# A change to a kernel

A Trainium2 kernel in raw Bass. Each change is traced through the code before it is run; then its result is given, and at the end why.

## The inputs

From the reference program:

~~~python
D_MODEL = 1024
BATCH = 1
SEQ = 1024
DEPTH = 2
N_META = 16
HEAD_DIM = 64
N_Q_HEADS = 16
N_KV_HEADS = 4
Q_PER_KV = N_Q_HEADS // N_KV_HEADS
D_ATTN = N_Q_HEADS * HEAD_DIM
D_KV = N_KV_HEADS * HEAD_DIM
WINDOW = 128
BLOCK = 128
ROPE_THETA = 10000.0
ATTN_SCALE = HEAD_DIM ** -0.5
NEG_INF = -1e30
D_SSM = D_MODEL // 2
SSM_GROUP = 16
N_SSM_GROUPS = D_SSM // SSM_GROUP
SSM_STATE = 64
DT_MIN = 1e-3
DT_MAX = 1e-1
D_FF = 4 * D_MODEL
RMS_EPS = 1e-6
D_IN = D_SSM + D_ATTN + 2 * D_KV + 2 * D_MODEL
kernel_name = "hybrid_s5_swa_sink_gated_block"
_drawn_inputs = setup_inputs
def setup_inputs(seed: int = 0) -> dict:
    key = jax.random.key(seed)
    ks = jax.random.split(key, 24)
    f32 = jnp.float32
    def nrm(k, shape, std):
        return std * jax.random.normal(k, shape, f32)
    G, N, C = N_SSM_GROUPS, SSM_STATE, SSM_GROUP
    a_im_init = math.pi * jnp.arange(N, dtype=f32)[None, None, :]
    return {
        "x": nrm(ks[0], (BATCH, SEQ, D_MODEL), 1.0),
        "meta_tokens": nrm(ks[1], (N_META, D_MODEL), 1.0),
        "norm_mix_pre": 1.0 + nrm(ks[2], (DEPTH, D_MODEL), 0.02),
        "norm_mix_post": 1.0 + nrm(ks[3], (DEPTH, D_MODEL), 0.02),
        "norm_mlp_pre": 1.0 + nrm(ks[4], (DEPTH, D_MODEL), 0.02),
        "norm_mlp_post": 1.0 + nrm(ks[5], (DEPTH, D_MODEL), 0.02),
        "w_in": nrm(ks[6], (DEPTH, D_MODEL, D_IN), D_MODEL ** -0.5),
        "ssm_a_re": -0.5 + nrm(ks[7], (DEPTH, G, N), 0.01),
        "ssm_a_im": a_im_init + nrm(ks[8], (DEPTH, G, N), 0.01),
        "ssm_log_dt": jax.random.uniform(ks[9], (DEPTH, G), f32, math.log(DT_MIN), math.log(DT_MAX)),
        "ssm_b_re": nrm(ks[10], (DEPTH, G, N, C), (2.0 * C) ** -0.5),
        "ssm_b_im": nrm(ks[11], (DEPTH, G, N, C), (2.0 * C) ** -0.5),
        "ssm_c_re": nrm(ks[12], (DEPTH, G, C, N), 0.5),
        "ssm_c_im": nrm(ks[13], (DEPTH, G, C, N), 0.5),
        "ssm_d": nrm(ks[14], (DEPTH, G, C), 1.0),
        "w_glu": nrm(ks[15], (DEPTH, D_SSM, D_SSM), D_SSM ** -0.5),
        "b_glu": nrm(ks[16], (DEPTH, D_SSM), 0.01),
        "attn_sinks": nrm(ks[17], (DEPTH, N_Q_HEADS), 0.5),
        "w_o_ssm": nrm(ks[18], (DEPTH, D_SSM, D_MODEL), D_SSM ** -0.5),
        "w_o_attn": nrm(ks[19], (DEPTH, D_ATTN, D_MODEL), D_ATTN ** -0.5),
        "w_out": nrm(ks[20], (DEPTH, D_MODEL, D_MODEL), D_MODEL ** -0.5),
        "w_up": nrm(ks[21], (DEPTH, D_MODEL, D_FF), D_MODEL ** -0.5),
        "w_down": nrm(ks[22], (DEPTH, D_FF, D_MODEL), D_FF ** -0.5),
    }
def setup_inputs(seed=0):
    import zlib
    import numpy as np
    out = dict(_drawn_inputs(seed))
    spreads = {}
    factors = {'norm_mix_post': 3.07,
     'norm_mlp_pre': 8.975,
     'norm_mlp_post': 9.74,
     'ssm_a_re': 64.0,
     'b_glu': 8.0,
     'attn_sinks': 8.0}
    for name, (base, spread) in spreads.items():
        noise = np.random.default_rng([zlib.crc32(name.encode()), seed]).standard_normal(out[name].shape)
        drawn = base * np.exp(spread * noise) if base else spread * noise
        out[name] = __import__('jax').numpy.asarray(drawn.astype(out[name].dtype))
    for name, factor in factors.items():
        out[name] = (out[name] * factor).astype(out[name].dtype)
    return out
~~~

## The kernel

This version passes the check below. Parts that the changes do not touch are left out, as marked.

~~~python
from contextlib import ExitStack
import numpy as np
import concourse.bass as bass
from concourse import mybir
P = 128
D = 1024
SEQ = 1024
NMETA = 16
DEPTH = 2
KD = D // P
L = SEQ + NMETA
NC3 = 3
CW = 348
LP = NC3 * CW
NBLK = SEQ // P
NH = 16
NKV = 4
HD = 64
# ... lines 19 to 30 left out
KEYS = 288
KOFF = 144
NEG = -1e30
S_U, S_Q, S_K, S_V, S_G = 0, 4, 12, 14, 16
S_OA, S_GLU, S_OS, S_OUT, S_FF = 32, 40, 44, 52, 60
STRIPS = 124
A_PER, B_PER = 75, 55
A_INIT, B_INIT = 4, 4
# ... lines 39 to 43 left out
ds = bass.ds
# ... lines 45 to 59 left out
A_PRE1, A_VT, A_POST1, B_PRE2, A_POST2 = 0, 9, 41, 22, 74
def build(nc, x, meta, norms, w_in, a_re, a_im, log_dt, b_re, b_im, c_re, c_im, d_skip, w_glu, b_glu, sinks,
          w_o_ssm, w_o_attn, w_out, w_up, w_down, cos_t, sin_t, mask_t, mask0_t, ident_t, out):
    with ExitStack() as ctx:
# ... lines 64 to 66 left out
        TL = KD * LP
        HH, HL = at("h_hi", [P, KD, LP], 0, F32R), at("h_lo", [P, KD, LP], TL, F32R)
# ... lines 69 to 78 left out
        sink = at("sink", [P, DEPTH, NH], M0 + 328)
        mask0 = at("mask0", [P, NMETA], M0 + 360)
        bgluh = at("bgluh", [P, DEPTH, 4], M0 + 376)
        stat = at("att_stat", [P, 6, NH], M0 + 384)
        M1 = M0 + 480
        MT = at("m_tiles", [P, 4, LP], M1)
        s_sb = at("s_sb", [P, 4, KEYS], M1)
# ... lines 86 to 91 stand in the diff
        P8s = at("p8_s", [P, RUN + 1, NP, 2], M1 + 3776)
        FB = at("f_b", [P, NP, 2], M1 + 4224)
        FBs = at("f_bs", [P, NP, 2], M1 + 4256)
        BB = at("b_bar", [P, 4, 2, CG], M1 + 4288)
        T1p = at("pool_t1", [P, P], M1 + 4416)
        T2p = at("pool_t2", [P, P], M1 + 4544)
        pm_sb = at("pm_sb", [P, 4, 32], M1 + 4672)
        assert M0 + 480 + 4800 <= (nc.sbuf_usable_end - base) // 4 - 8, (M1 + 4672, nc.sbuf_usable_end - base)
        QY = at("qy", [P, KD, LP], 2 * TL)
# ... lines 101 to 121 left out
        kst = at("kst", [P, NKV, KEYS], R2 + 4896)
# ... lines 123 to 129 left out
        vt = [at("v_feat0", [P, LP], R1 + 6320), at("v_feat1", [P, LP], M1)]
        XT = at("x_tok", [P, NBLK + 1, D], 0)
        OT = at("o_tok", [P, 2, D], 0)
        PA = ctx.enter_context(nc.psum_tensor("ps_a", [P, 3, 512], F32))
        PB = ctx.enter_context(nc.psum_tensor("ps_b", [P, 3, 512], F32))
        PC = ctx.enter_context(nc.psum_tensor("ps_c", [P, 2, 512], F32))
        PS = [PB[:, 0, :], PB[:, 1, :]]
        PT = [PB[:, 2, :], PC[:, 0, :]]
# ... lines 138 to 145 left out
        def sem(name):
            return ctx.enter_context(nc.semaphore(name))
# ... lines 148 to 152 left out
        strip_done = sem("strip_done")
        free_a = sem("free_a")
        free_b = sem("free_b")
# ... lines 156 to 177 left out
        v_tr = sem("v_tr")
        stage_qk = sem("stage_qk")
# ... lines 180 to 189 left out
        m0_done = [sem(f"meta_{k}") for k in ("scores", "max", "exp", "p", "tr", "pt", "pv", "y")]
# ... lines 191 to 208 left out
        ys_ready = sem("ys_ready")
        ge = [sem(f"gelu_{i}") for i in range(4)]
        z_ready = sem("z_ready")
        gate_loaded = [sem("gate_loaded0"), sem("gate_loaded1")]
# ... lines 213 to 221 left out
        passed = sem("passed")
# ... lines 223 to 236 left out
        def v3(t):
            return t.rearrange("p (c w) -> p c w", c=NC3)
        def pset(s):
            return PA if a_use(s) is not None else PB
        @block.sync
        def _(sp):
            sp.dma_start(ident[:, :], ident_t).then_inc(const_loaded, 16)
            sp.dma_start(XT[0:NMETA, 0, :], meta).then_inc(xtok_loaded, 16)
# ... lines 245 to 251 left out
            sp.dma_start(mask0[0:NMETA, :], mask0_t).then_inc(const_loaded, 16)
            sp.wait_ge(w_split, 1)
            sp.dma_start(WRAW[:, 0, :, :], W["w_in"][0:D, 0:P].rearrange("(k p) c -> p k c", p=P)).then_inc(w_loaded[0], 16)
            with sp.Fori(0, DEPTH) as l:
                S = l * STRIPS
                def strip(s, par, rows, row0, col0, ks):
                    sp.wait_ge(w_split, s + 1)
                    sp.sem_inc(passed, 1)
                    sp.dma_start(WRAW[:, par, 0:ks, :],
                                 rows[ds(row0, ks * P), ds(col0, P)].rearrange("(k p) c -> p k c", p=P)
                                 ).then_inc(w_loaded[par], 16)
# ... lines 263 to 286 left out
                sp.sem_inc(passed, 1)
                coef_loads(l * NB)
                def attention_loads(i, last=False):
# ... lines 290 to 293 left out
                    sp.sem_inc(passed, 1)
# ... lines 295 to 299 left out
                    sp.sem_inc(passed, 1)
# ... lines 301 to 316 left out
                def x_old(t, strips_done, j):
                    sp.wait_ge(strip_done, S + strips_done + 2)
                    sp.wait_ge(x_stored, 16 * ((1 + j) * KD + 16 * l))
                    sp.sem_inc(passed, 1)
# ... lines 321 to 341 left out
        def _(pe):
            pe.sem_inc(strip_done, 2)
            pe.sem_inc(sq_used, 2)
            pe.sem_inc(tr_done, 1)
            pe.wait_ge(const_loaded, 16 * 14)
            pe.wait_ge(xtok_loaded, 16 * (NBLK + 1))
            for k in range(KD):
# ... lines 349 to 352 left out
                pe.transpose(ps[:, 2, 0:NMETA], XT[0:NMETA, 0, k * P:(k + 1) * P],
                             ident[0:NMETA, 0:NMETA]).then_inc(init_tr, 1)
# ... lines 355 to 361 left out
            pe.wait_ge(free_a, A_INIT + 1)
            pre_stats(0)
            with pe.Fori(0, DEPTH) as l:
                S, A, B = l * STRIPS, l * A_PER + A_INIT, l * B_PER + B_INIT
                def post_stats(a, n):
                    pe.wait_ge(free_a, A + a + 1)
                    pe.wait_ge(mix_acc, l * 16 + n + 1)
                    for c in range(NC3):
                        mm = pe.matmul(PA[:, c, 0:CW], ones[:, :], MT[:, 0, c * CW:(c + 1) * CW], start=True, stop=True)
                    mm.then_inc(stat_done, 1)
                def ksteps(ps, par, ks, rh, rl, k0, total, waits=None):
                    for k in ks:
                        if waits:
                            waits(k)
                        for t, (w, r) in enumerate(((WHI, rh), (WHI, rl), (WLO, rh))):
                            for c in range(NC3):
                                mm = pe.matmul(ps[:, c, 0:CW], w[:, par, k, :], r[:, k0 + k, c * CW:(c + 1) * CW],
                                               start=(k == 0 and t == 0), stop=(k == total - 1 and t == 2))
                    return mm
                def take(s_static, s, i2):
                    pe.wait_ge(w_split, S + s + 3)
                    if a_use(s_static) is not None:
                        pe.wait_ge(free_a, A + a_use(s_static) + i2 + 1)
# ... lines 385 to 398 stand in the diff
                        pe.transpose(PA[:, n // 4, (n % 4) * P:(n % 4 + 1) * P],
# ... lines 400 to 421 stand in the diff
                for kv in range(NKV):
                    for g in range(2):
                        mm = pe.matmul(PO[HD * g:HD * g + HD, kv * 32:kv * 32 + 32], vmeta[0:NMETA, kv * HD:(kv + 1) * HD],
                                       ptm[0:NMETA, kv, g, :, :], start=True, stop=True)
                mm.then_inc(m0_done[6], 1)
                def scores(un, kv, n, ev=None):
                    if kv == 0:
                        pe.wait_ge(stage_qk, l * 9 + 2 + n)
                    if ev is not None:
                        pe.wait_ge(*ev)
                    for g in range(4):
                        hb = HD * (g % 2)
                        pe.wait_ge(stt_done, 4 * un + g + 1)
                        pe.matmul(PS[g % 2][:, 0:KEYS], qst[hb:hb + HD, 2 * kv + g // 2, :], kst[hb:hb + HD, kv, :],
# ... lines 436 to 455 left out
                def banks_free(un):
# ... lines 457 to 459 left out
                    pe.sem_inc(passed, 1)
# ... lines 461 to 491 left out
                def s5_c(b):
                    pe.wait_ge(s5_scan, b + 1)
                    pe.wait_ge(toe_loaded, 128 * (b + 1))
                    pe.sem_inc(passed, 1)
                    for g in range(8):
                        p, gb = g // 2, NS * (g % 2)
                        o = BK4[2 * (g % 2) + p // 2][:, (p % 2) * NCH:(p % 2 + 1) * NCH]
                        pe.matmul(o, Mtoe[:, g, :], Uch[:, g, :], start=True, stop=False)
                        for ri in range(2):
# ... lines 501 to 508 stand in the diff
                        kv = u8 % NKV
                        un = l * 32 + 8 * i + u8
                        ev = {0: (s5_ev, 3 * b + 1), 3: (s5_ev, 3 * b + 2), 4: (s5_ev, 3 * b + 3)}
                        if not first:
                            ev[1] = (s5_out_ev, b)
                        scores(un, kv, 2 * i + u8 // NKV, ev.get(u8 - 1))
                        gi = u8 // 2
                        if u8 % 2 == 0:
                            pe.wait_ge(w_split, S + S_G + gi + 4 * i + 3)
                            pe.wait_ge(free_a, A + a_use(S_G) + gi + 4 * i + 1)
                            ksteps(PA, gi % 2, range(0, 4), HH, HL, 0, KD)
                        else:
                            ksteps(PA, gi % 2, range(4, 8), HH, HL, 0, KD).then_inc(strip_done, 1)
                        if u8 == 0:
                            s5_a0(b, un)
                        elif u8 == 1 and not first:
                            banks_free(un)
                            s5_c(b - 1)
                        elif u8 == 3:
                            s5_a(b, un)
                        elif u8 == 4:
# ... lines 530 to 541 stand in the diff
                s5_c(l * NB + NB - 1)
                take(S_OA + 2, S_OA + 2, 0)
                ksteps(PA, 0, range(KD), HH, HL, 0, KD).then_inc(strip_done, 1)
                pe.wait_ge(s5_out_ev, NB * (l + 1))
                take(S_OA + 3, S_OA + 3, 0)
                ksteps(PB, 1, range(KD), HH, HL, 0, KD).then_inc(strip_done, 1)
                strips(S_OA + 4, 4, KD, HH, HL)
                zl = BL[:, 4:8, :]
                strips(S_GLU, 4, 4, BL, zl, waits=lambda k: pe.wait_ge(z_ready, l * 4 + k + 1))
                strips(S_OS, 8, 4, XR, XR[:, 4:8, :], waits=lambda k: pe.wait_ge(z2_ready, l * 4 + k + 1))
                strips(S_OUT, 8, KD, BH, BL, waits=lambda k: pe.wait_ge(mg_ready, l * KD + k + 1))
                post_stats(A_POST1, 8)
                take(S_FF, S_FF, 0)
                pe.wait_ge(free_b, B + B_PRE2 + 1)
                for k in range(KD):
                    pe.wait_ge(h_ready, l * 16 + 8 + k + 1)
                    mm = ksteps(PA, 0, [k], HH, HL, 0, KD)
                    if k == KD - 1:
                        mm.then_inc(strip_done, 1)
# ... lines 561 to 565 left out
                def quarter(q, first=False):
                    if first:
                        take(S_FF + 1, S_FF + 1, 0)
                        ksteps(PB, 1, range(KD), HH, HL, 0, KD).then_inc(strip_done, 1)
# ... lines 570 to 572 left out
                    strips(S_FF + 8, 8, KD, BH, BL, extra=q,
                           waits=lambda k: pe.wait_ge(hid_ready, l * 32 + q * 8 + k + 2))
# ... lines 575 to 578 left out
                pe.wait_ge(free_a, A + A_PER + 1)
                pre_stats(l * 16 + 16)
            A, B = DEPTH * A_PER + A_INIT, DEPTH * B_PER + B_INIT
# ... lines 582 to 590 left out
        def _(act):
            for k in range(2):
                act.sem_inc(u_stored[k], 16)
            act.sem_inc(g_stored, 16)
            def w_high(s, par, ks=KD):
                s2 = s[1]
                act.wait_ge(w_loaded[par], 16 * (s2 + 1))
                act.wait_ge(strip_done, s[0] + 1)
                act.activation(WHI[:, par, 0:ks, :], WRAW[:, par, 0:ks, :], ACT.Copy).then_inc(w_hi, 1)
# ... lines 600 to 603 left out
            for k in range(KD):
# ... lines 605 to 607 left out
                act.activation(X[:, k, 0:NMETA], ps[:, 2, 0:NMETA], ACT.Copy).then_inc(fr, 1)
# ... lines 609 to 616 left out
            with act.Fori(0, DEPTH) as l:
                S, S2 = l * STRIPS, l * (STRIPS // 2)
                A, B = l * A_PER + A_INIT, l * B_PER + B_INIT
                def nxt(s, i, ks=KD):
                    w_high((S + s + 1 + 2 * i, S2 + (s + 1) // 2 + i), (s + 1) % 2, ks)
                def freed(s):
                    return free_a if a_use(s) is not None else free_b
                def rsqrt0(sums, n, ps):
                    act.wait_ge(sums, n)
                    act.activation(v3(ny[:, :]), ps[:, :, 0:CW], ACT.Ln, scale=1.0 / D, bias=EPS).then_inc(ln_done, 1)
                    act.drain()
                    act.activation(ny[:, :], ny[:, :], ACT.Exp, scale=-0.5).then_inc(rs0_done, 1)
                rsqrt0(sq_used, l * 16 + KD + 2, PA)
                for k in range(KD):
                    act.wait_ge(hx_ready, l * 8 + k + 1)
                    act.activation(HH[:, k, :], nx[:, k % 2, :], ACT.Copy).then_inc(hx_hi, 1)
                with act.Fori(0, 2) as i:
                    for par in range(2):
                        nxt(S_U + par, i)
                        act.wait_ge(strip_done, S + S_U + par + 2 * i + 3)
                        act.activation(v3(ut[:, :]), pset(par)[:, :, 0:CW], ACT.Copy).then_inc(freed(par), 1)
                        act.drain()
                        act.wait_ge(u_stored[par], 16 * (2 * l + i) + 16)
                        act.activation(ust[:, par, :, :], ut[:, 0:L].rearrange("p (j t) -> p t j", t=CT),
                                       ACT.Copy).then_inc(u_copied, 1)
# ... lines 642 to 648 left out
                with act.Fori(0, 5) as i:
                    for par in range(2):
                        nxt(S_Q + par, i)
                        act.wait_ge(strip_done, S + S_Q + par + 2 * i + 3)
                        act.wait_ge(rope_done, l * 10 + 2 * i + par + 1)
                        for qd in range(4):
                            o, r = 32 * qd, 32 * (qd ^ 1)
                            act.activation(v3(rot[o:o + 32, :]), pset(par)[r:r + 32, :, 0:CW], ACT.Copy).then_inc(rot_ready, 1)
                act.wait_ge(pool_init, l * 5 + 6)
                act.wait_ge(rope_done, l * 10 + 11)
                for sh in range(2):
                    for dh in range(2):
                        mm = act.activation(kst[HD * dh:HD * dh + HD, sh::2, 0:NMETA],
                                            kbuf[HD * sh:HD * sh + HD, :, 0:NMETA], ACT.Copy)
                mm.then_inc(stage_qk, 1)
                def stage(n):
                    act.activation(qst[:, :, :], QY[:, :, ds(NMETA + n * P, P)], ACT.Copy)
                    for sh in range(2):
                        for dh in range(2):
                            mm = act.activation(kst[HD * dh:HD * dh + HD, sh::2, 32:KEYS],
                                                kbuf[HD * sh:HD * sh + HD, :, ds(NMETA + n * P, 2 * P)], ACT.Copy)
# ... lines 670 to 695 stand in the diff
                    act.wait_ge(s5_out, b + 1)
                    for p in (2, 3, 0, 1):
                        g0 = 4 * (p % 2) + p // 2
                        mm = act.activation(Uch[:, g0:g0 + 3:2, :], BK4[p][:, 0:2 * NCH].rearrange(
                            "p (a b) -> p a b", a=2), ACT.Copy)
# ... lines 701 to 705 left out
                def attention(i, first=False, last=False):
                    b = l * NB + i
                    for u8 in range(8):
                        kv = u8 % NKV
                        un = l * 32 + 8 * i + u8
# ... lines 711 to 714 left out
                        act.activation(stat[:, 5, 0:4], stat[:, 4, 0:4], ACT.Exp).then_inc(exp_done, 1)
# ... lines 716 to 721 left out
                        else:
                            act.wait_ge(strip_done, S + S_G + gi + 4 * i + 3)
                            act.wait_ge(g_stored, 16 * (l * 16 + 4 * i + gi) + 16)
                            act.activation(v3(gst[:, :]), PA[:, :, 0:CW], ACT.Tanh, scale=0.5).then_inc(free_a, 1)
                            act.wait_ge(free_a, A + a_use(S_G) + gi + 4 * i + 2)
# ... lines 727 to 738 left out
                        elif u8 == 3:
# ... lines 740 to 743 left out
                            act.activation(Min[:, :, :, :].rearrange("q p r w -> q (p r w)").rearrange("q (c w) -> q c w", c=2),
                                           PB[:, 0:2, :], ACT.Copy).then_inc(s5_ev, 1)
# ... lines 746 to 763 left out
                act.wait_ge(strip_done, S + 31 + 3)
                for k in range(KD):
                    act.wait_ge(y_out, l * 32 + 30 + k // 2)
                    act.activation(HH[:, k, :], QY[:, k, :], ACT.Copy).then_inc(ys_hi, 1)
                for par in range(2):
                    nxt(S_OA + par, 0)
                s5_outputs(NB - 1)
                def gelu(i):
                    act.wait_ge(yr_loaded, 64 * (l + 1))
                    act.activation(MT[:, 2, 0:L].rearrange("p (j t) -> p j t", t=CT),
                                   X[:, ds(i, 1), 0:L].rearrange("p o (t j) -> p (o j) t", t=CT), ACT.Square).then_inc(ge[0], 1)
                    act.wait_ge(ge[2], l * 4 + i + 1)
# ... lines 776 to 811 stand in the diff
                    act.activation(HH[:, k, :], X[:, k, :], ACT.Identity,
                                   scale=gains[:, ds(l, 1), 2, k:k + 1].rearrange("p a b -> p (a b)")).then_inc(hx_hi, 1)
                    square(k, l * 16 + 8)
                    act.dma_start(xd[k], X[:, k, :]).then_inc(x_stored, 16)
                rsqrt0(sq_used, l * 16 + 8 + KD + 2, PB)
                def up_strip(q, par, i):
                    act.wait_ge(relu_done, l * 32 + q * 8 + 2 * i + par + 1)
                    act.wait_ge(hid_ready, l * 32 + q * 8 + 2 * i + par + 1)
                    act.activation(MT[:, 3, :], MT[:, 2, :], ACT.Square)
                    act.drain()
                    act.activation(BH[:, ds(2 * i + par, 1), :], MT[:, 3:4, :], ACT.Copy).then_inc(ev_hi, 1)
                def mlp(q, first=False, last=False):
                    if first:
                        up_strip(0, 0, 0)
                        nxt(S_FF + 1, 0)
# ... lines 827 to 831 left out
                    with act.Fori(0, 4) as i:
                        for par in range(2):
                            nxt(S_FF + 8 + par, i + 8 * q)
                            if last:
                                t = 2 * i + par
                                if par == 0:
                                    act.wait_ge(free_a, A + a_use(S_FF + 8) + 8 * q + i + 2)
                                else:
                                    act.wait_ge(free_b, B + b_use(S_FF + 9) + 8 * q + i + 2)
                                act.wait_ge(mix_acc, l * 16 + 8 + t + 1)
                                act.activation(MT[:, 1:2, :], X[:, ds(t, 1), :], ACT.Square).then_inc(mix_sq, 1)
# ... lines 843 to 851 left out
            for n in range(NBLK):
# ... lines 853 to 856 left out
                act.activation(OT[:, n % 2, :].rearrange("p (c w) -> p c w", c=2), ps[:, 0:2, :], ACT.Copy).then_inc(fr, 1)
# ... lines 858 to 867 left out
        def _(dve):
            dve.sem_inc(w_split, 2)
            dve.sem_inc(free_a, 1)
            dve.sem_inc(free_b, 1)
            dve.sem_inc(rope_done, 1)
            dve.sem_inc(stt_done, 2)
            dve.sem_inc(y_out, 1)
            dve.sem_inc(hid_ready, 1)
            dve.sem_inc(pv_done, 1)
            def w_low(s, par, ks=KD):
                dve.wait_ge(w_hi, s + 1)
                dve.tensor_tensor(WLO[:, par, 0:ks, :], WRAW[:, par, 0:ks, :], WHI[:, par, 0:ks, :].bitcast(F32),
                                  ALU.subtract).then_inc(w_split, 1)
# ... lines 881 to 885 left out
            with dve.Fori(0, DEPTH) as l:
                S = l * STRIPS
                A, B = l * A_PER + A_INIT, l * B_PER + B_INIT
                def freed(s):
                    return free_a if a_use(s) is not None else free_b
                def rsqrt(ps, freed, r, rstd):
                    dve.wait_ge(ln_done, l * 4 + r + 1)
                    dve.tensor_scalar(v3(nv[:, :]), ps[:, :, 0:CW], 1.0 / D, EPS, ALU.mult, ALU.add).then_inc(freed, 1)
# ... lines 894 to 928 left out
                dve.sem_inc(passed, 1)
                def rope(par, i, s0, tile, dst):
                    w_low(S + s0 + par + 1 + 2 * i, (par + 1) % 2)
                    dve.drain()
                    dve.wait_ge(rot_ready, 4 * (l * 10 + tile + 1))
                    dve.tensor_tensor(v3(rt1[:, :]), pset(par)[:, :, 0:CW], v3(cosb[:, :]), ALU.mult).then_inc(freed(par), 1)
                    dve.tensor_tensor(rt2[:, :], rot[:, :], sinb[:, :], ALU.mult)
                    dve.drain()
                    for o, c0, c1 in dst:
                        mm = dve.tensor_tensor(o, rt1[:, c0:c1], rt2[:, c0:c1], ALU.add)
                    mm.then_inc(rope_done, 1)
                with dve.Fori(0, 4) as i:
                    for par in range(2):
                        rope(par, i, S_Q, 2 * i + par, [(QY[:, ds(2 * i + par, 1), :].rearrange("p o w -> p (o w)"), 0, LP)])
# ... lines 943 to 957 stand in the diff
                dve.tensor_reduce(st0[0], pflat, AX.X, ALU.max)
                dve.drain()
                dve.tensor_tensor(st0[1], st0[0], sk0, ALU.max)
                dve.drain()
                dve.tensor_tensor(pflat, pflat, st0[1].unsqueeze(2).to_broadcast([NMETA, NH, NMETA]), ALU.subtract)
                dve.tensor_tensor(st0[4], sk0, st0[1], ALU.subtract).then_inc(m0_done[1], 1)
                dve.wait_ge(m0_done[2], l + 1)
                dve.tensor_reduce(st0[3], pflat, AX.X, ALU.add)
                dve.drain()
                dve.tensor_tensor(st0[0], st0[3], st0[5], ALU.add)
                dve.drain()
# ... lines 969 to 974 stand in the diff
                    dve.wait_ge(pv_done, un + 2)
                    dve.tensor_copy(QY[:, 2 * kv:2 * kv + 2, ds(NMETA + n * P, P)],
                                    PO[:, 0:256].rearrange("p (a b) -> p a b", a=2)).then_inc(y_out, 1)
                def attention(i, first=False):
                    for u8 in range(8):
                        kv = u8 % NKV
                        un = l * 32 + 8 * i + u8
                        mask = mask_cur if u8 < 4 else mask_rest
                        dve.wait_ge(tr_done, un + 1)
                        for g in range(4):
                            dve.wait_ge(scores_done, 4 * un + g + 1)
                            dve.scalar_tensor_tensor(out=s_sb[:, g, :], in0=PS[g % 2][:, 0:KEYS], scalar=SCALE,
                                                     in1=mask[:, :], op0=ALU.mult, op1=ALU.add).then_inc(stt_done, 1)
                        dve.drain()
                        dve.tensor_reduce(stat[:, 0, 0:4], s_sb[:, :, :], AX.X, ALU.max)
# ... lines 990 to 994 left out
                        dve.tensor_tensor(stat[:, 4, 0:4], sk, stat[:, 1, 0:4], ALU.subtract).then_inc(m_ready, 1)
# ... lines 996 to 1005 left out
                        dve.tensor_tensor(pm_sb[:, :, :], s_sb[:, :, 0:32],
                                          stat[:, 1, 0:4].unsqueeze(2).to_broadcast([P, 4, 32]), ALU.mult)
                        for g in range(4):
                            mm = dve.tensor_scalar(s_sb[:, g, 32:KEYS], s_sb[:, g, 32:KEYS], stat[:, 1, g:g + 1], None, ALU.mult)
                        mm.then_inc(p_ready, 1)
                        if not (first and u8 == 0):
                            y_store(un - 1, (kv - 1) % NKV, 2 * i + (u8 - 1) // NKV)
                        dve.wait_ge(tr_done, un + 2)
                        dve.tensor_copy(pt_sb[:, 1, :, :], PT[1].rearrange("p (a b) -> p a b", a=4)).then_inc(pt_dve, 1)
                attention(0, first=True)
                with dve.Fori(1, NB) as i:
                    attention(i)
                y_store(l * 32 + 31, NKV - 1, NBLK - 1)
# ... lines 1019 to 1033 stand in the diff
                    tk = lambda t: t.rearrange("p (j t) -> p j t", t=CT)
                    dve.wait_ge(ge[0], l * 4 + i + 1)
                    dve.tensor_scalar(MT[:, 2, 0:L], MT[:, 2, 0:L], 0.044715, 1.0, ALU.mult, ALU.add)
                    dve.drain()
                    dve.tensor_tensor(tk(MT[:, 2, 0:L]), tk(MT[:, 2, 0:L]), yr, ALU.mult).then_inc(ge[2], 1)
                    dve.wait_ge(ge[3], l * 4 + i + 1)
                    dve.scalar_tensor_tensor(out=xz, in0=tk(MT[:, 3, 0:L]), scalar=1.0, in1=yr,
# ... lines 1041 to 1081 stand in the diff
                    t = 2 * i + par
                    dve.wait_ge(strip_done, S + S_FF + t + 16 * q + 3)
                    dve.scalar_tensor_tensor(out=v3(MT[:, 2, :]), in0=pset(par)[:, :, 0:CW], scalar=0.0,
                                             in1=v3(MT[:, 0, :]), op0=ALU.max, op1=ALU.mult).then_inc(relu_done, 1)
                    dve.drain()
                    dve.sem_inc(freed(par), 1)
                    dve.wait_ge(ev_hi, l * EVH + 16 + q * 8 + t + 1)
                    split_low(BL[:, ds(t, 1), :], MT[:, 3:4, :], BH[:, ds(t, 1), :], 1.0, hid_ready)
                def mlp(q, first=False):
                    if first:
                        up_strip(0, 0, 0)
                        w_low(S + S_FF + 2, 0)
                        up_strip(0, 1, 0)
                    with dve.Fori(int(first), 4) as i:
# ... lines 1096 to 1099 left out
                    dve.sem_inc(passed, 1)
                    with dve.Fori(0, 4) as i:
                        for par in range(2):
                            t = 2 * i + par
                            w_low(S + S_FF + 8 + par + 1 + 2 * i + 16 * q, (par + 1) % 2)
                            dve.wait_ge(strip_done, S + S_FF + 8 + t + 16 * q + 3)
                            xt = X[:, ds(t, 1), :].rearrange("p o (c w) -> p (o c) w", c=NC3)
                            dve.tensor_tensor(xt, xt, pset(par)[:, :, 0:CW], ALU.add).then_inc(freed(par), 1)
# ... lines 1108 to 1112 left out
        def _(pool):
            def await_(s, v):
                pool.wait_ge(s, v)
                pool.sem_inc(passed, 1)
            pool.sem_inc(mix_acc, 1)
            pool.sem_inc(x_ready, 1)
            pool.sem_inc(y_stored, 128)
# ... lines 1120 to 1122 left out
            pool.sem_inc(pool_init, 1)
# ... lines 1124 to 1130 left out
            with pool.Fori(0, DEPTH) as l:
                await_(h_ready, l * 16 + 8)
                await_(x_stored, 16 * (KD + 16 * l))
                pool.memset(kbuf[:, :, NMETA:KOFF], 0.0).then_inc(pool_init, 1)
                pool.memset(kst[:, :, :], 0.0).then_inc(pool_init, 1)
# ... lines 1136 to 1167 left out
                pool.sem_inc(s5_e[0], 1)
# ... lines 1169 to 1243 left out
                def input_matrices(i):
# ... lines 1245 to 1253 left out
                    pool.sem_inc(s5_min, 1)
                def batch(i):
# ... lines 1256 to 1263 left out
                    pool.sem_inc(s5_w, 1)
# ... lines 1265 to 1269 left out
                    tt(Gs[0:CG, :, 0:CG], Gs[0:CG, :, 0:CG], tg, ALU.add).then_inc(s5_g, 1)
# ... lines 1271 to 1296 left out
                    pool.sem_inc(s5_scan, 1)
# ... lines 1298 to 1303 left out
                def gate(t, par):
                    pool.dma_start(MT[:, par:par + 1, :], gd[ds(t, 1), :, :].rearrange("o p w -> p o w")).then_inc(gate_loaded[par], 16)
                A, B = l * A_PER + A_INIT, l * B_PER + B_INIT
# ... lines 1307 to 1313 left out
                with pool.Fori(1, 4) as i:
                    for par in range(2):
                        await_(free_a if par == 0 else free_b,
                                     (A + a_use(S_OA) if par == 0 else B + b_use(S_OA + 1)) + i + 1)
                        gate(8 + 2 * i + par, par)
                for par in range(2):
                    await_(free_a if par == 0 else free_b,
                                 (A + a_use(S_OA) if par == 0 else B + b_use(S_OA + 1)) + 4 + 1)
                    gate(par, par)
                with pool.Fori(1, 4) as i:
                    for par in range(2):
                        await_(free_a if par == 0 else free_b,
# ... lines 1326 to 1328 left out
                for j in range(2):
# ... lines 1330 to 1337 left out
                    with pool.Fori(0, KD) as t:
                        await_(mix_sq, l * 16 + 8 * j + t + 1)
                        tt(MT[:, 0, :], MT[:, 0, :], MT[:, 1, :], ALU.add).then_inc(mix_acc, 1)
                        pool.drain()
                    for k in range(KD):
                        await_(xo_loaded, 16 * (l * 16 + j * 8 + k + 1))
                        await_(post_scaled, l * 16 + j * 8 + k + 1)
                        tt(X[:, k, :], X[:, k, :], XO[:, k, :], ALU.add).then_inc(x_ready, 1)
# ... lines 1346 to 1381 left out
~~~

## The check

Each version is built for the chip and then run in the instruction-level simulator with its race detector on. The run must end, and the outputs must be finite and agree with the reference within bounds. A version can fail by a data race, a semaphore race, a deadlock, NaN or inf, wrong values, a read of memory that it has not written, or a refusal by the build. The simulator fills memory that was never written with NaN and refuses most reads of bytes that still belong to an earlier tile.

## Change 1, to the kernel above

~~~diff
--- before.py
+++ after.py
@@ -86,6 +86,7 @@
         mask_cur = at("mask_cur", [P, KEYS], M1 + 1152)
         mask_rest = at("mask_rest", [P, KEYS], M1 + 1440)
         pt_sb = at("pt_sb", [P, 2, 4, P], M1 + 1728)
+        m0p = pt_sb[:, 1, 0:2, :].rearrange("p a b -> p (a b)")
         PW = at("pw", [P, CT + 1, NP, 2], M1 + 2752)
         PWs = at("pw_s", [P, CT + 1, NP, 2], M1 + 3040)
         P8 = at("p8", [P, RUN + 1, NP, 2], M1 + 3328)
@@ -385,14 +386,27 @@
                     else:
                         pe.wait_ge(free_b, B + b_use(s_static) + i2 + 1)
                 def strips(s0, n, total, rh, rl, extra=0, waits=None):
-                    with pe.Fori(0, n // 2) as i:
+                    def strip(par, i, waits=None):
+                        take(s0 + par, extra * 16 + s0 + 2 * i + par, i + extra * 8)
+                        ksteps(pset(s0 + par), par, range(total), rh, rl, 0, total, waits).then_inc(strip_done, 1)
+                    if waits is not None:
+                        strip(0, 0, waits)
+                        strip(1, 0)
+                    with pe.Fori(0 if waits is None else 1, n // 2) as i:
                         for par in range(2):
-                            take(s0 + par, extra * 16 + s0 + 2 * i + par, i + extra * 8)
-                            ksteps(pset(s0 + par), par, range(total), rh, rl, 0, total, waits).then_inc(strip_done, 1)
+                            strip(par, i)
                 strips(S_U, 14, KD, HH, HL, waits=lambda k: pe.wait_ge(h_ready, l * 16 + k + 1))
-                for par in range(2):
-                    take(S_V + par, S_V + par, 0)
-                    ksteps(pset(S_V + par), par, range(KD), HH, HL, 0, KD).then_inc(strip_done, 1)
+                take(S_V, S_V, 0)
+                ksteps(pset(S_V), 0, range(KD), HH, HL, 0, KD).then_inc(strip_done, 1)
+                pe.wait_ge(stage_qk, l * 9 + 1)
+                pe.sem_inc(passed, 1)
+                for h in range(NH):
+                    kv, hb = h // 4, HD * (h % 2)
+                    mm = pe.matmul(PC[0:NMETA, h % 2, (h // 2) * 16:(h // 2 + 1) * 16], QY[hb:hb + HD, h // 2, 0:NMETA],
+                                   kst[hb:hb + HD, kv, 0:NMETA], start=True, stop=True)
+                mm.then_inc(m0_done[0], 1)
+                take(S_V + 1, S_V + 1, 0)
+                ksteps(pset(S_V + 1), 1, range(KD), HH, HL, 0, KD).then_inc(strip_done, 1)
                 def v_tokens(par):
                     pe.wait_ge(free_a, A + A_VT + par + 1)
                     for n in range(NBLK):
@@ -400,22 +414,15 @@
                                      vt[par][:, NMETA + n * P:NMETA + (n + 1) * P], ident[:, :])
                     pe.transpose(PA[0:NMETA, 2, 0:P], vt[par][:, 0:NMETA], ident[:, :]).then_inc(v_tr, 1)
                 v_tokens(0)
-                pe.wait_ge(stage_qk, l * 9 + 1)
-                pe.wait_ge(free_b, B + 8 + 1)
+                pe.wait_ge(m0_done[3], l + 1)
                 pe.sem_inc(passed, 1)
                 for h in range(NH):
-                    kv, hb = h // 4, HD * (h % 2)
-                    mm = pe.matmul(PS[h % 2][0:NMETA, (h // 2) * 16:(h // 2 + 1) * 16], QY[hb:hb + HD, h // 2, 0:NMETA],
-                                   kst[hb:hb + HD, kv, 0:NMETA], start=True, stop=True)
-                mm.then_inc(m0_done[0], 1)
-                v_tokens(1)
-                pe.wait_ge(m0_done[3], l + 1)
-                pe.sem_inc(passed, 1)
-                pflat = s_sb[:, :, :].rearrange("p a b -> p (a b)")
-                for h in range(NH):
-                    mm = pe.transpose(PT[0][0:NMETA, h * 16:(h + 1) * 16], pflat[0:NMETA, h * 16:(h + 1) * 16],
+                    mm = pe.transpose(PT[0][0:NMETA, h * 16:(h + 1) * 16], m0p[0:NMETA, h * 16:(h + 1) * 16],
                                       ident[0:NMETA, 0:NMETA])
                 mm.then_inc(m0_done[4], 1)
+                pe.wait_ge(free_b, B + 8 + 1)
+                v_tokens(1)
+                pe.wait_ge(free_a, A + A_VT + 2 + 1)
                 pe.wait_ge(m0_done[5], l + 1)
                 pe.sem_inc(passed, 1)
                 ptm = pt_sb[:, 0, 0:2, :].rearrange("p a b -> p (a b)").rearrange("p (v j g q) -> p v g j q", v=4, j=2, g=2)
@@ -501,8 +508,6 @@
                             mm = pe.matmul(o, W9[gb:gb + NS, p, ri, CG:CG + P], St[gb:gb + NS, p, ri, 0:NCH],
                                            start=False, stop=(ri == 1))
                     mm.then_inc(s5_out, 1)
-                pe.wait_ge(m0_done[7], l + 1)
-                pe.sem_inc(passed, 1)
                 def attention(i, first=False):
                     b = l * NB + i
                     for u8 in range(8):
@@ -530,12 +535,17 @@
                             s5_b(b, un)
                         if not (first and u8 == 0):
                             pv(un - 1, (kv - 1) % NKV)
+                        if first and u8 == 0:
+                            pe.wait_ge(m0_done[7], l + 1)
                         transposes(un, ev.get(u8) if u8 else None)
                 attention(0, first=True)
                 with pe.Fori(1, NB) as i:
                     attention(i)
                 pv(l * 32 + 31, NKV - 1)
-                strips(S_OA, 2, KD, HH, HL, waits=lambda k: pe.wait_ge(ys_ready, l * KD + k + 1))
+                for par in range(2):
+                    take(S_OA + par, S_OA + par, 0)
+                    ksteps(pset(S_OA + par), par, range(KD), HH, HL, 0, KD,
+                           waits=(lambda k: pe.wait_ge(ys_ready, l * KD + k + 1)) if par == 0 else None).then_inc(strip_done, 1)
                 pe.wait_ge(free_b, B + b_use(S_OA + 1) + 2)
                 pe.wait_ge(pt_act, l * 32 + 32)
                 pe.wait_ge(pt_dve, l * 32 + 32)
@@ -670,26 +680,28 @@
                     mm.then_inc(stage_qk, 1)
                 for k in range(2):
                     act.wait_ge(u_stored[k], 16 * (2 * l + 2) + 16)
-                for par in range(2):
-                    nxt(S_V + par, 0)
-                    act.wait_ge(strip_done, S + S_V + par + 3)
-                    act.activation(v3(vt[par][:, :]), pset(par)[:, :, 0:CW], ACT.Copy).then_inc(freed(par), 1)
-                    if par == 0:
-                        stage(0)
-                for par in range(2):
+                nxt(S_V, 0)
+                act.wait_ge(strip_done, S + S_V + 3)
+                act.activation(v3(vt[0][:, :]), PA[:, :, 0:CW], ACT.Copy).then_inc(free_a, 1)
+                nxt(S_V + 1, 0)
+                act.wait_ge(m0_done[1], l + 1)
+                act.activation(m0p[0:NMETA, :], m0p[0:NMETA, :], ACT.Exp)
+                act.activation(stat[0:NMETA, 5, :], stat[0:NMETA, 4, :], ACT.Exp).then_inc(m0_done[2], 1)
+                stage(0)
+                act.wait_ge(strip_done, S + S_V + 4)
+                act.activation(v3(vt[1][:, :]), PB[:, :, 0:CW], ACT.Copy).then_inc(free_b, 1)
+                def v_rows(par):
                     act.wait_ge(v_tr, l * 2 + par + 1)
                     act.activation(Vb[:, 1:NBLK + 1, par * P:(par + 1) * P],
                                    PA[:, 0:2, :].rearrange("p c (n w) -> p (c n) w", n=4), ACT.Copy)
                     for g in range(4):
                         mm = act.activation(vmeta[32 * g:32 * g + NMETA, par * P:(par + 1) * P], PA[0:NMETA, 2, 0:P], ACT.Copy)
                     mm.then_inc(free_a, 1)
-                pflat = s_sb[:, :, :].rearrange("p a b -> p (a b)")
-                act.wait_ge(m0_done[1], l + 1)
-                act.activation(pflat[0:NMETA, 0:256], pflat[0:NMETA, 0:256], ACT.Exp)
-                act.activation(stat[0:NMETA, 5, :], stat[0:NMETA, 4, :], ACT.Exp).then_inc(m0_done[2], 1)
+                v_rows(0)
                 act.wait_ge(m0_done[4], l + 1)
                 act.activation(pt_sb[0:NMETA, 0, 0:2, :], PT[0][0:NMETA, 0:256].rearrange("p (a b) -> p a b", a=2),
                                ACT.Copy).then_inc(m0_done[5], 1)
+                v_rows(1)
                 act.wait_ge(m0_done[6], l + 1)
                 def s5_outputs(i):
                     b = l * NB + i
@@ -776,36 +788,39 @@
                     act.activation(MT[:, 3, 0:L], MT[:, 2, 0:L], ACT.Tanh, scale=0.7978845608028654).then_inc(ge[3], 1)
                     act.wait_ge(ev_f, l * EVF + i + 1)
                     act.activation(BL[:, ds(i, 1), :], X[:, ds(4 + i, 1), :], ACT.Copy, scale=0.5).then_inc(ev_hi, 1)
-                with act.Fori(1, 4) as i:
-                    for par in range(2):
-                        nxt(S_OA + par, i)
-                    gelu(i - 1)
-                gelu(3)
+                nxt(S_OA, 1)
+                for i in range(4):
+                    nxt(S_OA + 3 + i, 0)
+                    gelu(i)
+                nxt(S_OA + 7, 0)
+                nxt(S_GLU, 0, 4)
                 with act.Fori(0, 2) as i:
                     for par in range(2):
-                        nxt(S_GLU + par, i, 4)
                         act.wait_ge(strip_done, S + S_GLU + par + 2 * i + 3)
                         act.activation(v3(MT[:, 2, :]), pset(par)[:, :, 0:CW], ACT.Tanh, scale=0.5,
                                        bias=bgluh[:, ds(l, 1), ds(2 * i + par, 1)].rearrange("p a b -> p (a b)")
                                        ).then_inc(freed(par), 1)
+                        nxt(S_GLU + par + 1, i, 4)
                         act.wait_ge(ev_f, l * EVF + 4 + 2 * i + par + 1)
                         act.activation(XR[:, ds(2 * i + par, 1), :], MT[:, 3:4, :], ACT.Copy, scale=0.25).then_inc(ev_hi, 1)
-                with act.Fori(0, 4) as i:
-                    for par in range(2):
-                        nxt(S_OS + par, i, KD if par else 4)
+                def merge(i, ks):
+                    for par in range(2):
+                        nxt(S_OS + par + 1, i, ks)
                         act.wait_ge(ev_f, l * EVF + 8 + 2 * i + par + 1)
                         act.activation(BH[:, ds(2 * i + par, 1), :], MT[:, 3:4, :], ACT.Copy, scale=0.5).then_inc(ev_hi, 1)
+                with act.Fori(0, 3) as i:
+                    merge(i, 4)
+                merge(3, KD)
                 act.wait_ge(mg_ready, l * KD + KD)
                 act.sem_inc(passed, 1)
                 with act.Fori(0, 4) as i:
                     for par in range(2):
-                        nxt(S_OUT + par, i)
                         act.wait_ge(strip_done, S + S_OUT + par + 2 * i + 3)
                         act.wait_ge(mix_acc, l * 16 + 2 * i + par + 1)
                         act.activation(v3(MT[:, 1, :]), pset(par)[:, :, 0:CW], ACT.Square).then_inc(mix_sq, 1)
                         act.activation(X[:, ds(2 * i + par, 1), :].rearrange("p o (c w) -> p (o c) w", c=NC3),
                                        pset(par)[:, :, 0:CW], ACT.Copy).then_inc(freed(par), 1)
-                nxt(S_FF, 0)
+                        nxt(S_OUT + par + 1, i)
                 rsqrt0(stat_done, l * 2 + 1, PA)
                 for k in range(KD):
                     act.wait_ge(x_ready, l * 16 + k + 2)
@@ -943,15 +958,13 @@
                 dve.wait_ge(x_stored, 16 * (KD + 16 * l))
                 for par in range(2):
                     rope(par, 0, S_K, 8 + par, [(kbuf[:, par, 0:NMETA], 0, NMETA), (kbuf[:, par, KOFF:], NMETA, L)])
-                for par in range(2):
-                    w_low(S + S_V + par + 1, (par + 1) % 2)
-                pflat = s_sb[0:NMETA, :, :].rearrange("p a b -> p (a b)")[:, 0:256].rearrange("p (h k) -> p h k", h=NH)
+                w_low(S + S_V + 1, 1)
+                pflat = m0p[0:NMETA, :].rearrange("p (h k) -> p h k", h=NH)
                 st0 = [stat[0:NMETA, r, :] for r in range(6)]
                 sk0 = sink[0:NMETA, ds(l, 1), :].rearrange("p a b -> p (a b)")
                 dve.wait_ge(m0_done[0], l + 1)
-                dve.wait_ge(v_tr, 2 * l + 2)
                 for e in range(2):
-                    dve.scalar_tensor_tensor(out=pflat[:, e::2, :], in0=PS[e][0:NMETA, 0:P].rearrange("p (h k) -> p h k", h=NH // 2),
+                    dve.scalar_tensor_tensor(out=pflat[:, e::2, :], in0=PC[0:NMETA, e, 0:P].rearrange("p (h k) -> p h k", h=NH // 2),
                                              scalar=SCALE, in1=mask0[0:NMETA, :].unsqueeze(1).to_broadcast([NMETA, NH // 2, NMETA]),
                                              op0=ALU.mult, op1=ALU.add)
                 dve.drain()
@@ -969,6 +982,7 @@
                 dve.reciprocal(st0[1], st0[0])
                 dve.drain()
                 dve.tensor_tensor(pflat, pflat, st0[1].unsqueeze(2).to_broadcast([NMETA, NH, NMETA]), ALU.mult).then_inc(m0_done[3], 1)
+                w_low(S + S_V + 2, 0)
                 dve.wait_ge(m0_done[6], l + 1)
                 dve.tensor_copy(QY[:, :, 0:NMETA], PO[:, 0:P].rearrange("p (t q) -> p t q", t=KD)).then_inc(m0_done[7], 1)
                 def y_store(un, kv, n):
@@ -1019,15 +1033,12 @@
                 with dve.Fori(0, KD) as k:
                     dve.wait_ge(ys_hi, l * KD + k + 1)
                     split_low(HL[:, ds(k, 1), :], QY[:, ds(k, 1), :], HH[:, ds(k, 1), :], 1.0, ys_ready)
-                def m1(i):
-                    for par in range(2):
-                        w_low(S + S_OA + par + 1 + 2 * i, (par + 1) % 2)
-                        t = 2 * i + par
-                        dve.wait_ge(strip_done, S + S_OA + t + 3)
-                        dve.wait_ge(gate_loaded[par], 16 * (l * 8 + i + 1))
-                        dve.scalar_tensor_tensor(out=QY[:, ds(t, 1), :].rearrange("p o (c w) -> p (o c) w", c=NC3),
-                                                 in0=v3(MT[:, par, :]), scalar=1.0, in1=pset(par)[:, :, 0:CW],
-                                                 op0=ALU.add, op1=ALU.mult).then_inc(freed(par), 1)
+                def m1(t):
+                    par = t % 2
+                    dve.wait_ge(strip_done, S + S_OA + t + 3)
+                    dve.wait_ge(gate_loaded[par], 16 * (l * 8 + t // 2 + 1))
+                    dve.scalar_tensor_tensor(out=v3(QY[:, t, :]), in0=v3(MT[:, par, :]), scalar=1.0, in1=pset(par)[:, :, 0:CW],
+                                             op0=ALU.add, op1=ALU.mult).then_inc(freed(par), 1)
                 def gelu(i):
                     yr = X[:, ds(i, 1), 0:L].rearrange("p o (t j) -> p (o j) t", t=CT)
                     xz = X[:, ds(4 + i, 1), 0:L].rearrange("p o (j t) -> p (o j) t", t=CT)
@@ -1041,41 +1052,43 @@
                                              op0=ALU.add, op1=ALU.mult).then_inc(ev_f, 1)
                     dve.wait_ge(ev_hi, l * EVH + i + 1)
                     split_low(BL[:, ds(4 + i, 1), :], X[:, ds(4 + i, 1), :], BL[:, ds(i, 1), :], 0.5, z_ready)
-                m1(0)
                 dve.memset(X[:, 4:8, L:LP], 0.0)
-                with dve.Fori(1, 4) as i:
-                    m1(i)
-                    gelu(i - 1)
-                gelu(3)
+                for t in range(8):
+                    w_low(S + S_OA + t + 1, (t + 1) % 2)
+                    if 3 <= t < 7:
+                        gelu(t - 3)
+                    m1(t)
+                w_low(S + S_GLU + 1, 1, 4)
                 with dve.Fori(0, 2) as i:
                     for par in range(2):
                         k = 2 * i + par
-                        w_low(S + S_GLU + par + 1 + 2 * i, (par + 1) % 2, 4)
-                        dve.drain()
                         if par == 0:
                             dve.wait_ge(free_a, A + a_use(S_GLU) + i + 2)
                         else:
                             dve.wait_ge(free_b, B + b_use(S_GLU + 1) + i + 2)
                         dve.scalar_tensor_tensor(out=MT[:, 3:4, :], in0=MT[:, 2:3, :], scalar=1.0, in1=X[:, ds(4 + k, 1), :],
                                                  op0=ALU.add, op1=ALU.mult).then_inc(ev_f, 1)
+                        w_low(S + S_GLU + par + 2 + 2 * i, par, 4)
                         dve.wait_ge(ev_hi, l * EVH + 4 + k + 1)
                         split_low(XR[:, ds(4 + k, 1), :], MT[:, 3:4, :], XR[:, ds(k, 1), :], 0.25, z2_ready)
-                with dve.Fori(0, 4) as i:
+                def merge(i, ks):
                     for par in range(2):
                         t = 2 * i + par
-                        w_low(S + S_OS + par + 1 + 2 * i, (par + 1) % 2, KD if par else 4)
                         dve.wait_ge(strip_done, S + S_OS + t + 3)
                         dve.wait_ge(gate_loaded[par], 16 * (l * 8 + 4 + i + 1))
                         dve.scalar_tensor_tensor(out=v3(MT[:, 2, :]), in0=v3(MT[:, par, :]), scalar=1.0,
                                                  in1=pset(par)[:, :, 0:CW], op0=ALU.add, op1=ALU.mult).then_inc(freed(par), 1)
                         dve.drain()
                         dve.tensor_tensor(MT[:, 3:4, :], MT[:, 2:3, :], QY[:, ds(t, 1), :], ALU.add).then_inc(ev_f, 1)
+                        w_low(S + S_OS + par + 2 + 2 * i, par, ks)
                         dve.wait_ge(ev_hi, l * EVH + 8 + t + 1)
                         split_low(BL[:, ds(t, 1), :], MT[:, 3:4, :], BH[:, ds(t, 1), :], 0.5, mg_ready)
+                with dve.Fori(0, 3) as i:
+                    merge(i, 4)
+                merge(3, KD)
                 with dve.Fori(0, 4) as i:
                     for par in range(2):
-                        w_low(S + S_OUT + par + 1 + 2 * i, (par + 1) % 2)
-                w_low(S + S_FF + 1, 1)
+                        w_low(S + S_OUT + par + 2 + 2 * i, par)
                 post_norm(0, 1, 1, pre=2)
                 rsqrt(PB, free_b, 2, MT[:, 0, :])
                 def up_strip(q, par, i):
~~~

### Trace

1. The hunks, in order.
- Names: `m0p` is a view of `pt_sb[:, 1, 0:2, :]`, words M1+2240 to M1+2495.
- PE `strips`: strips 0 and 1 are peeled, with the waits only on strip 0; the Fori then starts at 1.
- PE V section: meta scores move between strips S_V and S_V+1, into `PC`. Meta transposes read `m0p`, write `PT[0]`, and move ahead of `pe.wait_ge(free_b, B + 8 + 1)`. A `free_a` wait is added.
- PE attention: the `m0_done[7]` wait moves to just before the first `transposes`. S_OA strips 0 and 1 are written out.
- ACT: V evacuations, meta Exp, `stage(0)` and `v_rows` are reordered; `nxt` calls shift in OA, GLU, OS and OUT.
- DVE: meta softmax works on `m0p` and reads `PC`; `w_low` calls shift to match; `m1`, `gelu` and `merge` are restructured.

2. Peeled strips. For `strips(S_U, 14, ...)`, strip(0,0) waits for every k of `h_ready`, strip(1,0) has none, then i = 1..6. Total 2 + 12 = 14. The rhs tiles are the same for all strips, and PE has already met every wait in program order. For `S_GLU`, n = 4: strips 0, 1, then i = 1 gives 2 and 3. With n = 2 the loop would be Fori(1, 1); that is why S_OA's first pair is written out. Counts hold.

3. Weight chain, GLU to FF. `nxt(s, i)` converts strip s+1+2i. `nxt(S_OA + 7, 0)` gives 40, `nxt(S_GLU, 0, 4)` gives 41, the GLU loop gives 42, 43, 44, 45; `merge` i = 0..2 gives 46 to 51 with 4 k-tiles; `merge(3, KD)` gives 52 and 53; the OUT loop gives 54 to 61, where 60 is S_FF. DVE's `w_low` follows the same list: 40 at t = 7, 41, 42 to 45, 46 to 51, 52 and 53, 54 to 61, with the same k counts. Strip 40 is converted at 8 k-tiles by both engines, and PE uses only 4 of them. No strip is skipped or doubled.

4. Does OA with gelu hang? ACT: 35, then 36 and gelu(0), 37 and gelu(1), and so on. DVE at t = 3: `w_low` of 36, gelu(0), m1(3). ACT's conversion of 37 needs strip 35 done; PE's strip 35 needs `free_b` from m1(1), already issued before gelu(0). The middle trip t = 5 has the same shape one pair later; t = 7 has no gelu. No cycle appears.

5. GLU loses a `dve.drain()`. Its stt reads X[4+k], written by gelu. Each gelu then waits `ev_hi`, which ACT raises only after the matching `ev_f`, so the write's completion is observed before the GLU reads. `MT[:, 2]` comes from ACT behind the `free_a`/`free_b` wait. Ordered.

6. Meta scores in `PC`. Even heads use rows 0-63 and bank `PC[:, 0]`, odd heads rows 64-127 and bank `PC[:, 1]`. The Trainium skill's PSUM page says different row tiles may not access one bank at the same time; the parity split keeps them apart. Columns run to 128. `PC` is outside the strip sets PA and PB. Of the previous layer's readers, the last `y_store` raises `y_out`, ACT waits for it before `ys_hi`, and PE waits `ys_ready`; `pt_dve` and `s5_out_ev` are also awaited by PE.

7. Does the V section deadlock? PE's scores need `stage_qk` l*9+1, raised by ACT before V. DVE does `w_low` of S_V+1 and then the softmax start; ACT evacuates S_V, converts S_V+1's successor (strip S_V done suffices), and does the Exp. `v_rows(0)`, `m0_done[4]`, then `v_rows(1)` match PE's order of v_tokens(0), transposes, v_tokens(1). `free_a` goes A+10, A+11, A+12; the added wait is A+9+2+1 = A+12. It progresses.

8. `m0p` as operand: written by DVE before Exp, read by PE after `m0_done[3]`; `ptm` sits in slot 0, so it is disjoint. The old `dve.wait_ge(v_tr, 2 * l + 2)` guarded `s_sb` against `vt[1]`, both at M1; `vt[1]` ends at M1+1044, below 2240. That removal closes for this tile; the addresses of the rope buffers are left out.

9. Meta transposes: is `PT[0]` free when they write? `PT = [PB[:, 2, :], PC[:, 0, :]]`, so `PT[0]` is PB's third bank. PE has just computed strip S_V+1 into `pset(S_V + 1)`, which is PB, all three banks at columns 0:348. ACT empties it with `act.activation(v3(vt[1][:, :]), PB[:, :, 0:CW], ACT.Copy).then_inc(free_b, 1)`, reaching B+9. The PE order is now: strip S_V+1, `v_tokens(0)`, `pe.wait_ge(m0_done[3], l + 1)`, 16 transposes into `PT[0][0:NMETA, ...]`, and only then `pe.wait_ge(free_b, B + 8 + 1)`.

10. Could another wait order that ACT read ahead of the transposes? `v_tokens(0)` waits `free_a` A+10, raised by the `vt[0]` copy, earlier on ACT. `m0_done[3]` comes from DVE after `m0_done[2]`, which ACT raises at the second Exp, before `stage(0)` and before the `vt[1]` copy. `m0_done[0]`, at the head of that chain, is raised before strip S_V+1 is even issued. So nothing the transposes wait on follows the `vt[1]` copy. In layer 0 PE may overwrite bank 2, partitions 0-15, columns 0-255 while or before ACT reads them. Before the change, the same `free_b` wait stood ahead of both meta scores and transposes.

11. If the write lands first, token columns of `vt[1]` from chunk 2 hold probabilities; if it overlaps, it is a bank collision. Even when ACT wins on time, no semaphore joins the two accesses.

12. The moved `m0_done[7]` wait: PE's first `scores` write `PS` in PB0 and PB1, and `PC` is next written by `transposes`, behind the wait. Other uses of `PC` in the left-out S5 lines cannot be judged.

13. Weighing: the weight pipeline, peeled waits and new PC banks trace cleanly, and no deadlock was found. The unordered PB bank 2 write against ACT's `vt[1]` read exists on every schedule, first met in layer 0, before values could be compared. The forecast is a data race on PSUM.

Verdict before the run: it fails with a data race (chance of passing: 4 in 100).

### Result

The version failed with a data race.

~~~text
PsumBankConflict: PSUM bank conflict (core 0): Activation READ(ps_b) and the earlier PE WRITE(ps_b) both use PSUM bank 5, partitions 0-31, and nothing orders them: the earlier instruction is PE instruction #1284 and engine Activation is only synchronized with PE instructions through #1264.
Prior Instruction I-1582 :  PE Matmult out=[dt.float32@ps_b_set+1184:[[1536, 16], [1, 16]]] in=[dt.float32@ident_59_set:[[128, 16], [1, 16]], dt.float32@pt_sb_71_set+672:[[1024, 16], [1, 16]]] start_tensor_calc=True stop_tensor_calc=True is_transpose=True tile_size=(32, 32) tile_position=(0, 0) 
Current Instruction I-6202 : ACT Activation wait:S[strip_done]>=R[Activation_tmp_6199] out=[dt.float32@v_feat1_116_set:[[1044, 128], [1, 1044]]] in=[dt.float32@ps_b_set:[[1536, 128], [512, 3], [1, 348]], 0, 1, 0] func=ActivationFunctionType.Copy  update:S[free_b]++1
~~~

## Trying a fix

Steps 9 and 10 already found this. The earlier write is a meta transpose of `m0p` into `PT[0]`, bank 2 of `ps_b` (PSUM bank 5), and the current read is the `vt[1]` copy that raises `free_b`. Moving the `B + 8 + 1` wait ahead of the transposes keeps their early place.

~~~diff
--- before.py
+++ after.py
@@ -415,4 +415,5 @@
                     pe.transpose(PA[0:NMETA, 2, 0:P], vt[par][:, 0:NMETA], ident[:, :]).then_inc(v_tr, 1)
                 v_tokens(0)
+                pe.wait_ge(free_b, B + 8 + 1)
                 pe.wait_ge(m0_done[3], l + 1)
                 pe.sem_inc(passed, 1)
@@ -421,5 +422,4 @@
                                       ident[0:NMETA, 0:NMETA])
                 mm.then_inc(m0_done[4], 1)
-                pe.wait_ge(free_b, B + 8 + 1)
                 v_tokens(1)
                 pe.wait_ge(free_a, A + A_VT + 2 + 1)
~~~

The copy of `vt[1]` completes before the transposes, and `v_tokens(1)` stays behind the same wait. No cycle arises: that copy needs strip S_V+1 and, through `m0_done[1]`, the meta scores, all issued earlier on PE. `m0_done[7]` is covered too, since the first unit's third `stt_done` wait follows DVE's read of `PO`. The remaining risk is a second fault in the restructured gelu and merge parts or in left-out buffer addresses. Chance of passing: 88 in 100.

The patched version failed with a data race.

~~~text
RaceCondition: Single-core race (core 0)
WRITE(m_tiles_67) without proper synchronization with prior op READ(m_tiles_67) which is DVE instruction #689, but this WRITE is only synchronized with DVE instructions through #687.
Prior Instruction I-9398 : DVE TensorScalarPtr out=[dt.float32r@z2_split_55_set:R[DVE_tmp_9385][[8352, 128], [1, 1044]]] in=[dt.float32@m_tiles_67_set+3132:[[4176, 128], [1, 1044]], 0.25, dt.float32@z2_split_55_set:R[DVE_tmp_9403][[8352, 128], [1, 1044]]] op0=AluOpType.mult reverse0=False op1=AluOpType.subtract reverse1=False apply_transpose=False is_tensor_scalar_addr=False is_scalar_tensor_tensor=True is_tensor_tensor_scan=False negate_second_output=False  update:S[z2_ready]++1
[cut]
~~~

### A second try, on top of the first

The `ps_b` fault is gone; another that it hid now shows. DVE #689 is GLU's `split_low`, which reads `MT[:, 3:4, :]` (`m_tiles_67` +3132) with factor 0.25. The writer's line is cut; it is DVE's next GLU `scalar_tensor_tensor` by this count: that trip's `ev_f` write would be #687, `w_low` #688, `split_low` #689. ACT raised `ev_hi` after `ev_f`, so the wait covers #687 only. The next write of `MT[:, 3:4, :]` then lacks an order after #689; the change dropped the `dve.drain()` that supplied it. Step 5 checked only values read. The drain must stand between each `split_low` and the next write, so it goes at the head of the trip. `merge` still drains before writing the tile.

~~~diff
--- before.py
+++ after.py
@@ -1063,4 +1063,5 @@
                     for par in range(2):
                         k = 2 * i + par
+                        dve.drain()
                         if par == 0:
                             dve.wait_ge(free_a, A + a_use(S_GLU) + i + 2)
~~~

The drain retires `split_low` before `MT[:, 3:4, :]` is overwritten, on both parities and across loop trips. It alters no semaphore count and waits only for DVE work already issued, so it cannot close a cycle. In `merge`, `MT[:, 2, :]` is covered by `ev_hi` and `MT[:, 3:4, :]` by its own drain. What remains is a fault later in the run or in layer 1, where left-out lines could matter. Chance of passing: 88 in 100.

The patched version passed the check.

The run confirms both patches together; the patched version was not run on a chip. The first supplies the missing order on `PB[:, 2]`, the second on `MT[:, 3:4, :]`. Given up is the overlap of the meta transposes with ACT's `vt[1]` copy; they still precede `v_tokens(1)`. The early `w_low` stays. On the first GLU trip the drain has no earlier GLU `split_low` to retire.

## Why change 1 failed

The rule for the first fault is in the Trainium skill's PSUM page: two engines on one bank and quadrant at the same time collide, so an order must join them. Before the change, `pe.wait_ge(free_b, B + 8 + 1)` stood ahead of both the meta scores and the meta transposes.

The second fault follows the rule that the check applied: an overwrite of a tile has to be ordered after the last read of it, on the same engine too. Of the waiting engine's own earlier work, a wait on another engine's answer orders only what that engine had observed, and `ev_hi` answers the `ev_f` raised before `split_low` reads the tile. Before the change, the `dve.drain()` after `w_low` retired the previous trip's `split_low`.

On a chip (not run) a PSUM collision gives error 1004 and wrong reads; an earlier write leaves probabilities in `vt[1]`.

The trace in hindsight. The forecast was right, by the real cause. Steps 9 and 10 decided it, and they hold: they placed `PT[0]` in the third bank of `PB` and followed every wait ahead of the transposes back to work before the `vt[1]` copy.

Step 5 judged the removed `dve.drain()` by the reads of X[4+k] and `MT[:, 2]` alone. It left untested the rewriting of `MT[:, 3:4, :]` after the previous `split_low`, so its closing "Ordered." does not hold for that tile, and the run after the first try stopped there. Step 12 rests partly on left-out S5 lines, as it says. The deadlock checks of steps 4 and 7 are not contradicted by the patched version, which ran to the end.

To carry over. When a wait is moved down past PSUM writes, resolve each alias to its physical bank and check whether any remaining wait descends from the last read of that bank, not merely from earlier work on the same engine. When a drain is removed, test the overwrites that follow it as well as the reads.
